# A change to a kernel

A Trainium2 kernel in Tile. Each change is traced through the code before it is run; then its result is given, and at the end why.

## The inputs

From the reference program:

~~~python
D_MODEL = 2048
BATCH = 1
SEQ = 256
DEPTH = 1
N_MEM = 256
D_MIX = 2 * D_MODEL
D_SSD = D_MIX // 2
D_SC = D_MIX - D_SSD
SSD_HEADDIM = 64
SSD_HEADS = D_SSD // SSD_HEADDIM
SSD_GROUPS = 4
SSD_STATE = 128
SSD_CONV = 4
SSD_CHUNK = 256
D_XBC = D_SSD + 2 * SSD_GROUPS * SSD_STATE
DT_MIN = 1e-3
DT_MAX = 1e-1
SC_CONV = 3
SC_GROUPS = 16
XA_HEADS = 4
XA_HEADDIM = 128
D_XA = XA_HEADS * XA_HEADDIM
D_FF = ((8 * D_MODEL + 3 * 256 - 1) // (3 * 256)) * 256
NORM_EPS = 1e-5
D_IN_PROJ = D_SSD + D_XBC + SSD_HEADS + 3 * D_SC
IN_SPLITS = [D_SSD,
             D_SSD + D_XBC,
             D_SSD + D_XBC + SSD_HEADS,
             D_SSD + D_XBC + SSD_HEADS + D_SC,
             D_SSD + D_XBC + SSD_HEADS + 2 * D_SC]
kernel_name = "hybrid_ssd_shortconv_memxattn_trunk"
~~~

The reference program's inputs, by name, type and shape:

~~~text
x: float32 [1, 256, 2048]
mem: float32 [1, 256, 2048]
norm_mix: float32 [1, 2048]
w_in: float32 [1, 2048, 11296]
ssd_conv_w: float32 [1, 4, 3072]
ssd_conv_b: float32 [1, 3072]
dt_bias: float32 [1, 32]
a_log: float32 [1, 32]
d_skip: float32 [1, 32]
ssd_norm: float32 [1, 2048]
sc_conv_w: float32 [1, 3, 2048]
sc_norm: float32 [1, 2048]
w_out: float32 [1, 4096, 2048]
mem_norm: float32 [2048]
norm_xa: float32 [1, 2048]
w_q: float32 [1, 2048, 512]
w_k: float32 [1, 2048, 512]
w_v: float32 [1, 2048, 512]
w_o: float32 [1, 512, 2048]
norm_ffn: float32 [1, 2048]
w_gate: float32 [1, 2048, 5632]
w_up: float32 [1, 2048, 5632]
w_down: float32 [1, 5632, 2048]
norm_final: float32 [2048]
~~~

## The kernel

This version passes the check below. Parts that the changes do not touch are left out, as marked.

~~~python
import concourse.bass as bass
import concourse.tile as tile
from concourse import mybir
F32 = mybir.dt.float32
F32R = mybir.dt.float32r
AF = mybir.ActivationFunctionType
ALU = mybir.AluOpType
PSUM = bass.MemoryType.PSUM
DRAM = bass.MemoryType.DRAM
T = 256
D = 2048
KT = D // 128
FF = 5632
# ... lines 14 to 19 stand in the diff
EPS = 1e-5
NEG = -3.0e38
XSCALE = 128.0 ** -0.5
_W = [("nmix", 16), ("nmem", 16), ("nxa", 16), ("nffn", 16),
      ("nssd", 16), ("nsc", 16), ("cw", 96), ("cb", 24), ("sw", 48),
      ("dsk", 16), ("dtb", 32), ("alog", 32)]
# ... lines 26 to 31 left out
SCOL = {"scu": 5152, "scb": 7200, "scc": 9248}
def mixer_groups():
    o = []
    for g in range(4):
        o += [("B", BT + g, g), ("C", CT + g, g)]
        z = [("z", ZT + t, t) for t in range(4 * g, 4 * g + 4)]
        x = [("xs", XT + t, t) for t in range(4 * g, 4 * g + 4)]
        o += z[0:2] + x[0:2] + z[2:4] + x[2:4]
    ssd = [o[i:i + 4] for i in range(0, 40, 4)]
    sc = [(k, n) for n in range(4) for k in ("scc", "scu", "scb")]
    return sc[0:2] + ssd[0:2] + [a for p in zip(sc[2:10], ssd[2:10]) for a in p] + sc[10:]
# ... lines 43 to 48 stand in the diff
        if n in SEVEN:
            plan = {2: ("g2 g3 g4 u2 u3 u4", "g5 g6 g7 u5 u6 u7"),
                    3: ("g3 g4 u3", "g5 u4 g6", "g7 u5 u6 u7")}[SEVEN[n]]
            for q, rest in enumerate(plan):
                o.append([(("g", n, q), ("u", n, q))])
                k = [(a[0], n, int(a[1])) for a in rest.split()]
                o += [[(a,) for a in k[i:i + 2]] for i in range(0, len(k), 2)]
        else:
            o += [[((m, n, c),), ((m, n, c + 1),)] for m in "gu" for c in range(0, KT // 2, 2)]
    return o
def down_units():
# ... lines 60 to 69 left out
        o.append([(a,) for a in plain[-tail:]])
    return o
def out_units():
    o, q = [], len(OUT_GAPS)
    plain = [("wo", n, c) for n in (2, 3) for c in range(q, KT)]
    for c, k in enumerate(OUT_GAPS):
        o += [[(a,) for a in plain[i:min(i + 2, k)]] for i in range(0, k, 2)]
        del plain[:k]
        o.append([(("wo", 2, c), ("wo", 3, c))])
    return o + [[(a,) for a in plain[i:i + 2]] for i in range(0, len(plain), 2)]
def order_of(units):
    return [k for u in units for part in u for k in part]
# ... lines 82 to 89 stand in the diff
    p += [(("o", n, c), 1024) for n in range(4) for c in range(2)]
    p += [(k, 1024) for k in order_of(ffn_units() + down_units())]
    return p
def trunk(tc, wst, vecs, xp, xtp, mp, mtp, wdt_in, nfin, outp):
    nc = tc.nc
    plan = stream_plan()
    index = {k: i for i, (k, _) in enumerate(plan)}
    offs, o = [], 0
    for _, w in plan:
        offs.append(o)
        o += 128 * w
    from contextlib import ExitStack
    with ExitStack() as ctx:
        E = ctx.enter_context
        cp = E(tc.tile_pool(name="const", bufs=1))
        rawp = E(tc.tile_pool(name="raw", bufs=6))
        hip = E(tc.tile_pool(name="hi", bufs=4))
        lop = E(tc.tile_pool(name="lo", bufs=4))
        sp = E(tc.tile_pool(name="slots", bufs=63))
        tp = E(tc.tile_pool(name="tmp", bufs=8))
        gtp = E(tc.tile_pool(name="gate", bufs=4))
        bp = E(tc.tile_pool(name="blocks", bufs=2))
        fp = E(tc.tile_pool(name="feat", bufs=3))
        accp = E(tc.tile_pool(name="acc", bufs=4, space=PSUM))
        mscp = E(tc.tile_pool(name="msc", bufs=4, space=PSUM))
        drp = E(tc.tile_pool(name="scr", bufs=1, space=DRAM))
        E(tc.manual_schedule(engines={mybir.EngineType.PE, mybir.EngineType.SP}))
        cnt = [0]
        def nm(s):
            cnt[0] += 1
            return f"{s}{cnt[0]}"
        def slot(shape=(128, 512), dt=F32):
            return sp.tile(list(shape), dt, tag="s", name=nm("s"))
        def tmp(shape=(128, T)):
            return tp.tile(list(shape), F32, tag="t", name=nm("t"))
        def acc():
            return accp.tile([128, 512], F32, tag="a", name=nm("a"))
        def msc():
            return mscp.tile([128, 512], F32, tag="m", name=nm("m"))
        mm = nc.tensor.matmul
        act = nc.scalar.activation
        tt = nc.vector.tensor_tensor
        ts = nc.vector.tensor_scalar
        stt = nc.vector.scalar_tensor_tensor
        gtt = nc.gpsimd.tensor_tensor
        raws, his, los = {}, {}, {}
        nload, nsplit = [0], [0]
        before = {}
        def load_to(n):
            while nload[0] < min(n, len(plan)):
                i = nload[0]
                w = plan[i][1]
                for f in before.pop(i, ()):
                    f()
                r = rawp.tile([128, 1024], F32, tag="r", name=nm("r"))
                nc.sync.dma_start(r[:, :w], wst[offs[i]:offs[i] + 128 * w].rearrange("(p n) -> p n", p=128))
# ... lines 146 to 152 stand in the diff
            a, b = slice(0, 512), slice(512, 1024)
            f = bp.tile([128, 1024], F32, tag="b", name=nm("b"))
            tt(f[:, a], g[:, a], u[:, a], ALU.add)
            tt(u[:, a], u[:, a], u[:, b], ALU.add)
            tt(f[:, b], f[:, a], u[:, b], ALU.add)
            tt(g[:, a], f[:, b], g[:, b], ALU.add)
            pair_parts[key] = []
            for x in (f[:, a], f[:, b], g[:, a]):
                h, l = slot(dt=F32R), slot(dt=F32R)
                nc.scalar.copy(h, x)
                tt(l, x, h.bitcast(F32), ALU.subtract)
                pair_parts[key].append((h, l))
        def split_to(n):
# ... lines 166 to 184 left out
        def v(name, i):
            return vec[:, VOFF[name] + i:VOFF[name] + i + 1]
# ... lines 187 to 191 left out
        def hilo(src):
            a = slot(dt=F32R)
            nc.scalar.copy(a[:, 0:T], src)
            tt(a[:, T:], src, a[:, 0:T].bitcast(F32), ALU.subtract)
            return a
# ... lines 197 to 203 left out
        def small(name):
            return cp.tile([128, 2], F32, tag=name, name=nm(name), bufs=4)
        def feature_sums(src):
            ps = flip(src)
            e = small("rv")
            n = len(src)
            with tc.high_priority():
                if n == 1:
                    nc.vector.tensor_reduce(e, ps[:, 0:T].rearrange("p (b f) -> p b f", b=2),
                                            axis=mybir.AxisListType.X, op=ALU.add)
                else:
                    nc.vector.tensor_reduce(e, ps[:, 0:n * T].rearrange("p (i b f) -> p b i f", i=n, b=2),
                                            axis=mybir.AxisListType.XY, op=ALU.add)
            return e
        def inv_rms(e, n):
            r = small("rr")
            with tc.high_priority():
                ts(e, e, 1.0 / n, EPS, ALU.mult, ALU.add)
                gtt(r, e, half[:, 0:2], op=ALU.pow)
            return r
        def bcast(r):
            ps = msc()
            for tb in range(2):
                nc.tensor.transpose(ps[:, tb * 128:tb * 128 + 128],
                                    r[:, tb:tb + 1].to_broadcast([128, 128]), ident)
            return ps
        def tok_mm(ps, key, blocks, tbs, start, stop, ks=(0, 1)):
            h, l = fin(key)
            for i in ks:
                w = slice(i * 512, i * 512 + 512)
                for tb in tbs:
                    ah, al = blocks(i, tb)
                    first = start if isinstance(start, bool) else tb in start
                    mm(ps[tb], ah, h[:, w], start=first and i == ks[0], stop=False)
                    mm(ps[tb], al, h[:, w], start=False, stop=False)
            for i in ks:
                for tb in tbs:
                    mm(ps[tb], blocks(i, tb)[0], l[:, i * 512:i * 512 + 512], start=False, stop=stop and i == ks[-1])
        def side_blocks(tiles, k0):
            def blocks(i, tb):
                a = tiles[k0 + i]
                hi, lo = a if isinstance(a, tuple) else (a[:, 0:T], a[:, T:])
                return hi[:, tb * 128:tb * 128 + 128], lo[:, tb * 128:tb * 128 + 128]
            return blocks
        def turn_blocks(src):
            t = bp.tile([128, 1024], F32, tag="b", name=nm("b"))
# ... lines 250 to 259 stand in the diff
            nc.sync.dma_start(w.rearrange("t p k -> p t k"), t.rearrange("p (t k) -> p t k", t=2))
            return w
        def get(w):
            d = fp.tile([128, 1024], F32, tag="f", name=nm("f"))
            nc.sync.dma_start(d.rearrange("p (x c) -> p x c", x=8),
                              w.rearrange("t (a i) (b c) -> (i b) (t a) c", a=4, b=4))
            return d.rearrange("p (x f j) -> p f x j", x=8, f=4)
        now = [0]
        procs = []
        ready = {}
        def step():
            alive = []
            cur = list(procs)
            procs.clear()
            for p in cur:
                try:
                    next(p)
                    alive.append(p)
                except StopIteration:
                    pass
            procs[:0] = alive
        def done(k):
            ready[k] = now[0]
# ... lines 283 to 289 stand in the diff
            split_to(last + 1)
# ... lines 291 to 297 stand in the diff
                procs.extend(post if isinstance(post, list) else [post])
            now[0] += 1
        def fin(key):
            i = index[key]
            return his[i], los.get(i)
        U = cp.tile([128, T], F32, name="U")
        ident = cp.tile([128, 128], F32, name="ident")
        half = cp.tile([128, 8], F32, name="half")
        c0 = VOFF["nmix"] + 16
        wdt = slot()
# ... lines 308 to 322 left out
        def ahead_of(i, f):
            before.setdefault(i, []).append(f)
# ... lines 325 to 334 left out
        nc.gpsimd.affine_select(out=ident, in_=U[:, 128:], pattern=[[1, 128]], compare_op=ALU.is_equal,
                                fill=0.0, base=0, channel_multiplier=-1)
        nc.gpsimd.affine_select(out=U[:, 0:128], in_=U[:, 0:128], pattern=[[1, 128]], compare_op=ALU.is_ge,
                                fill=0.0, base=0, channel_multiplier=-1)
        warm = msc()
        for _ in range(3):
            mm(warm[:, 0:T], U[:, 128:], U, start=True, stop=True)
        xn, mh = {}, {}
        scales = {}
        def prep_x(kt):
            xn[kt] = hilo_scaled(xraw[kt // 2][:, (kt % 2) * T:(kt % 2) * T + T], v("nmix", kt))
# ... lines 346 to 379 left out
        dtn = cp.tile([128, 2, H], F32, name="dtn")
        nacs = cp.tile([128, 2, H], F32, name="nacs")
        scr = drp.tile([H, 384], F32, name="acsT")
        def dt_proc():
# ... lines 384 to 396 left out
            with tc.high_priority():
                d = tmp((128, 2, H))
                nc.vector.tensor_reduce(d, ps[:, 0:T].rearrange("p (b c h) -> p b h c", b=2, c=4),
                                        axis=mybir.AxisListType.X, op=ALU.add)
                tt(d, d, scales["x"].unsqueeze(2).to_broadcast([128, 2, H]), ALU.mult)
                bias = vec[:, VOFF["dtb"]:VOFF["dtb"] + H].unsqueeze(1).to_broadcast([128, 2, H])
# ... lines 403 to 431 left out
            pt = msc()
            mm(pt[0:H, 0:T], adt[:, 0, :], U, start=True, stop=False)
            mm(pt[0:H, 128:T], adt[:, 1, :], U[:, 0:128], start=False, stop=True)
            act(nacs, ps[:, 0:2 * H].rearrange("p (b c) -> p b c", b=2), AF.Identity, scale=-1.0)
            at = slot()
            nc.scalar.copy(at[0:H, 0:T], pt[0:H, 0:T])
            nc.scalar.copy(at[0:H, T:384], pt[0:H, 128:T])
            nc.scalar.dma_start(scr, at[0:H, 0:384])
            yield from decay(0)
        procs.append(x_scales())
        procs.append(dt_proc())
        procs.append(mem_scales())
# ... lines 444 to 450 stand in the diff
            d = get(w)
            yield
            if isinstance(groups[n], tuple):
                yield from posts[groups[n][0]](groups[n][1], d)
                return
            for f, (kind, _, j) in enumerate(groups[n]):
                p = posts[kind](j, d[:, f])
                if next(p, 0) is None:
                    procs.append(p)
                if f < 3 and not (kind == "xs" and j % 2 == 0):
                    yield
        def after(k, p):
# ... lines 463 to 776 stand in the diff
            for i, (hi, lo) in enumerate(parts):
                tt(xy[:, i * w:i * w + w], hi.bitcast(F32), lo.bitcast(F32), ALU.add)
            a11, a21, a12, a22, *o = [xy[:, i * 128:i * 128 + 128] for i in range(8)]
            tt(o[0], a21, a22, ALU.subtract)
            tt(o[1], a11, o[0], ALU.subtract)
            tt(o[2], a21, a11, ALU.subtract)
            tt(o[3], a12, o[1], ALU.subtract)
            seven_a[key] = []
            if wide:
                h, l = slot(dt=F32R), slot(dt=F32R)
                nc.scalar.copy(h, xy[:, 512:])
# ... lines 788 to 796 left out
        def seven_mm(part, raw, sa, g, u, p, start, stop):
            gh, gl = fin(part[0])
            uh, ul = fin(part[1])
            t1, t2, t4 = pair_parts.pop(part[0])
            a, b = slice(0, 512), slice(512, 1024)
            for group in (((p[0], raw(0, 0), (gh[:, a], gl[:, a])), (g[0], raw(1, 0), (gh[:, b], gl[:, b]))),
                          ((p[3], sa[2], (uh[:, a], ul[:, a])), (p[1], sa[0], t1)),
                          ((p[2], sa[1], t2), (g[1], raw(1, 1), t4), (u[0], sa[3], (uh[:, b], ul[:, b])))):
                for ps, (ah, al), (bh, bl) in group:
                    mm(ps, ah, bh, start=any(ps is q for q in start), stop=False)
# ... lines 807 to 812 stand in the diff
        def wo_post(n, accs):
            add_to_res(n, accs, h1s)
            if n == 0:
                act(small("rv"), half[:, 0:2], AF.Exp)
            if n == 3:
                xa["sc"] = token_scale("xsc", h1s, XSCALE)
            yield from to_features(n, "nxa", h1g)
        def mem_pair(p):
            load_pair(mp, mraw, p)
            procs.append(after(1, mem_post(p)))
# ... lines 823 to 854 left out
        for i, parts in enumerate(units_o):
# ... lines 856 to 859 left out
            keys = [k for part in parts for k in part]
# ... lines 861 to 875 left out
        def heads(accs, r, dst, steps=(1, 1, 1)):
            t = turn_blocks(scaled(accs, r))
            yield from wait(steps[0])
            w = put(t)
            yield from wait(steps[1])
            d = get(w)
            yield from wait(steps[2])
# ... lines 883 to 892 left out
        for m, tiles in (("k", mh), ("q", h1g)):
# ... lines 894 to 947 left out
        def park(n):
            yield from wait(12)
# ... lines 950 to 969 left out
        def ahead(key, n=2):
# ... lines 971 to 1049 left out
        for i, parts in enumerate(ffn_units()):
# ... lines 1051 to 1072 left out
        gain = []
# ... lines 1074 to 1166 left out
        for i, parts in enumerate(units):
            if len(parts[0]) == 2 and parts[0][0] != ("d", 0, 0):
                sums_at.setdefault(max(0, i - 2), []).append(parts[0][0])
        for i, parts in enumerate(units):
# ... lines 1171 to 1222 left out
    groups = []
# ... lines 1224 to 1235 left out
    for key, w in plan:
# ... lines 1237 to 1253 left out
    part = {
        "nmix": _cols(g["norm_mix"][0]), "nmem": _cols(g["mem_norm"]), "nxa": _cols(_turned(g["norm_xa"][0])),
        "nffn": _cols(_rest_turned(g["norm_ffn"][0])), "nssd": _cols(g["ssd_norm"][0]),
        "nsc": _cols(_quads(g["sc_norm"][0])), "cw": _cols(g["ssd_conv_w"][0].T), "cb": _cols(g["ssd_conv_b"][0]),
        "sw": _cols(_quads(g["sc_conv_w"][0].T)), "dsk": _cols(np.repeat(g["d_skip"][0], 64)),
        "dtb": np.broadcast_to(g["dt_bias"][0], (128, H)), "alog": np.broadcast_to(g["a_log"][0], (128, H)),
# ... lines 1260 to 1288 left out
~~~

## The check

Each version is built for the chip and then run in the instruction-level simulator with its race detector on. The run must end, and the outputs must be finite and agree with the reference within bounds. A version can fail by a data race, a semaphore race, a deadlock, NaN or inf, wrong values, a read of memory that it has not written, or a refusal by the build. The simulator fills memory that was never written with NaN and refuses most reads of bytes that still belong to an earlier tile. Tile gives a tile its slot at its first write; tiles of one tag take their slots in the order in which the code first writes them, while other ready work may be reordered; a deadlock over slots is found when the kernel is built.

## Change 1, to the kernel above

~~~diff
--- before.py
+++ after.py
@@ -14,6 +14,7 @@
 FT = FF // 128
 FN = FF // 512
 SEVEN = {n: 3 if n < 10 else 2 for n in range(1, 11)}
+IN_SEVEN = range(2, 14, 2)
 OUT_GAPS = (2, 5, 4, 5)
 GAPS = {0: (2, 4, 5, 4, 5, 4), 2: (2, 3, 2, 3, 2, 3, 2, 3)}
 H = 32
@@ -43,6 +44,17 @@
 def out_order():
     late = (6, 7, 14, 15)
     return ([(n, c) for n in range(2) for c in range(KT) if c not in late] + [(n, c) for n in range(2) for c in late])
+def in_units():
+    o = []
+    for n in range(2, 22, 2):
+        g, u = [[("in", n + i, c) for c in range(KT // 2)] for i in range(2)]
+        if n in IN_SEVEN:
+            o += [[(g[0], u[0])], [(g[2],)], [(g[1], u[1])]]
+            k = g[3:] + u[2:]
+        else:
+            k = g + u
+        o += [[(a,) for a in k[i:i + 2]] for i in range(0, len(k), 2)]
+    return o
 def ffn_units():
     o = [[((m, 0, c),)] for h in range(2) for m in "gu" for c in range(4 * h, 4 * h + 4)]
     for n in range(1, FN):
@@ -82,8 +94,7 @@
 def stream_plan():
     p = [(("a0",), 512), (("b0",), 512)]
     p += [(("ab", kt), 1024) for kt in range(1, KT)]
-    for n in range(2, 22):
-        p += [(("in", n, c), 1024) for c in range(KT // 2)]
+    p += [(k, 1024) for k in order_of(in_units())]
     p += [(("wo", n, c), 1024) for n, c in out_order()]
     p += [(k, 1024) for k in order_of(out_units())]
     p += [((m, c), 1024) for m in "kqv" for c in range(KT // 2)]
@@ -146,7 +157,8 @@
                 raws[i] = r
                 nload[0] += 1
         held, pair_parts = {}, {}
-        second_of = {part[1]: part[0] for u in out_units() + ffn_units() + down_units() for part in u if len(part) == 2}
+        second_of = {part[1]: part[0] for u in in_units() + out_units() + ffn_units() + down_units()
+                     for part in u if len(part) == 2}
         first_of = set(second_of.values())
         def pair_sums(key, u):
             g = held.pop(key)
@@ -250,10 +262,15 @@
             for tb in range(2):
                 nc.vector.transpose(t[:, tb * 512:tb * 512 + 512], src[tb])
             return t
-        def scaled(accs, r):
+        def scaled(accs, r, adds=None):
             o = [slot() for _ in range(2)]
             for tb in range(2):
-                act(o[tb], accs[tb], AF.Identity, scale=r[:, tb:tb + 1])
+                src = accs[tb]
+                if adds is not None:
+                    c, op = adds[tb]
+                    tt(o[tb], src, c, op)
+                    src = o[tb]
+                act(o[tb], src, AF.Identity, scale=r[:, tb:tb + 1])
             return o
         def put(t):
             w = drp.tile([2, 128, 512], F32, tag="w", name=nm("w"), bufs=2)
@@ -283,7 +300,7 @@
         def is_ready(k):
             return ready.get(k, 1 << 30) < now[0]
         AHEAD = 6
-        def unit(parts, post=None):
+        def unit(parts, post=None, steps=True):
             first = [index[k] for k in parts[0][0]]
             last = max([index[k] for ks, _ in parts for k in ks])
             load_to(last + AHEAD - 1)
@@ -291,7 +308,8 @@
             for i, (ks, fn) in enumerate(parts):
                 fn()
                 if i == 0:
-                    step()
+                    if steps:
+                        step()
                     split_to(last + 3)
             load_to(last + AHEAD)
             if post is not None:
@@ -444,7 +462,7 @@
         posts = {}
         groups = mixer_groups()
         def group_post(n, accs):
-            t = turn_blocks(scaled(accs, scales["x"]))
+            t = turn_blocks(scaled(accs, scales["x"], in_corr.pop(n, None)))
             yield
             w = put(t)
             yield
@@ -463,314 +481,9 @@
             for _ in range(k):
                 yield
             yield from p
-        def first_unit(kt):
-            def part(key, o, ps):
-                tok_mm(ps, key, side_blocks(xn, kt - o), (0, 1), kt == 0, kt == KT - 1, (o,))
-            def loads():
-                if kt + 2 < KT:
-                    prep_x(kt + 2)
-            if kt == 0:
-                unit([([("a0",)], lambda: (part(("a0",), 0, first[0]), loads())),
-                      ([("b0",)], lambda: part(("b0",), 0, first[1]))])
-            else:
-                key = ("ab", kt)
-                unit([([key], lambda: (part(key, 0, first[0]), part(key, 1, first[1]), loads()))],
-                     [group_post(0, first[0]), after(2, group_post(1, first[1]))] if kt == KT - 1 else None)
-        first = [[f(), f()] for f in (acc, msc)]
-        with tc.manual_schedule(engines={mybir.EngineType.Activation, mybir.EngineType.DVE}):
-            prep_x(0)
-            split_to(1)
-            split_to(2)
-            prep_x(1)
-        for kt in range(KT):
-            first_unit(kt)
-        ys = {}
-        decs = {}
-        def decay(g):
-            h0 = 8 * g
-            full, part = [], []
-            decs[g] = full, part
-            for i in range(4):
-                t = slot()
-                nc.scalar.dma_start(t.rearrange("p (h l) -> p h l", h=2),
-                                  scr[h0 + 2 * i:h0 + 2 * i + 2, 0:T].unsqueeze(0).to_broadcast([128, 2, T]))
-                full.append(t)
-                if i % 2 == 0:
-                    t = slot()
-                    k = h0 + 2 * i
-                    nc.scalar.dma_start(t.rearrange("p (h l) -> p h l", h=4),
-                                      scr[k:k + 4, T:384].unsqueeze(0).to_broadcast([128, 4, 128]))
-                    part.append(t)
-            for i in range(4):
-                t = full[i].rearrange("p (h l) -> p h l", h=2)
-                nc.gpsimd.affine_select(out=t[:, :, 0:128], in_=t[:, :, 0:128], pattern=[[0, 2], [1, 128]],
-                                        compare_op=ALU.is_ge, fill=NEG, base=0, channel_multiplier=-1)
-                if i % 2 == 0:
-                    t = part[i // 2].rearrange("p (h l) -> p h l", h=4)
-                    nc.gpsimd.affine_select(out=t, in_=t, pattern=[[0, 4], [1, 128]],
-                                            compare_op=ALU.is_ge, fill=NEG, base=0, channel_multiplier=-1)
-            yield
-            yield
-            for i in range(4):
-                yield
-                for h in range(2):
-                    b = nacs[:, :, h0 + 2 * i + h]
-                    t = full[i][:, h * T:h * T + T]
-                    act(t, t, AF.Exp, bias=b[:, 0:1])
-                    t = part[i // 2][:, (i % 2) * T + h * 128:(i % 2) * T + h * 128 + 128]
-                    act(t, t, AF.Exp, bias=b[:, 1:2])
-                done(("dec", g, i))
-        cbs = {}
-        bct = {}
-        def runs(a):
-            return a.rearrange("p (x j) -> p x j", x=8)
-        def conv_post(src, ct, dst, key):
-            u = tmp()
-            nc.scalar.copy(runs(u), src)
-            a = tmp()
-            act(a, u, AF.Identity, bias=v("cb", ct), scale=v("cw", 4 * ct + 3))
-            for k in (2, 1, 0):
-                d = 3 - k
-                stt(a[:, d:], u[:, 0:T - d], v("cw", 4 * ct + k), a[:, d:], ALU.mult, ALU.add)
-            act(dst, a, AF.Silu)
-            done(key)
-        def b_post(g, src):
-            bct[g] = slot()
-            conv_post(src, 16 + g, bct[g][:, 0:T], ("B", g))
-            return
-            yield
-        def c_post(g, src):
-            conv_post(src, 20 + g, bct[g][:, T:], ("C", g))
-            yield
-            yield
-            yield
-            cb = msc()
-            bt, ct = bct[g][:, 0:T], bct[g][:, T:]
-            mm(cb[:, 0:T], bt[:, 0:128], ct, start=True, stop=True)
-            mm(cb[:, T:384], bt[:, 128:], ct[:, 128:], start=True, stop=True)
-            cs = slot()
-            nc.scalar.copy(cs[:, 0:384], cb[:, 0:384])
-            full, part = decs[g]
-            for i in range(4):
-                yield
-                while not is_ready(("dec", g, i)):
-                    yield
-                t = full[i].rearrange("p (h l) -> p h l", h=2)
-                tt(t, t, cs[:, 0:T].unsqueeze(1).to_broadcast([128, 2, T]), ALU.mult)
-                t = part[i // 2][:, (i % 2) * T:(i % 2) * T + T].rearrange("p (h l) -> p h l", h=2)
-                tt(t, t, cs[:, T:384].unsqueeze(1).to_broadcast([128, 2, 128]), ALU.mult)
-                done(("S", g, i))
-        yzs = {}
-        def xs_post(g, j, src):
-            t = 4 * g + j
-            xs = slot()
-            conv_post(src, t, xs[:, 0:T], ("xs", t))
-            yield
-            yield
-            yield
-            pt = msc()
-            for tb in range(2):
-                nc.tensor.transpose(pt[:, tb * 128:tb * 128 + 128], xs[:, tb * 128:tb * 128 + 128], ident)
-            yield
-            xd = xs[:, T:].rearrange("p (b h f) -> p b h f", b=2, h=2)
-            tt(xd, pt[:, 0:T].rearrange("p (b h f) -> p b h f", b=2, h=2),
-               dtn[:, :, 2 * t:2 * t + 2].unsqueeze(3).to_broadcast([128, 2, 2, 64]), ALU.mult)
-            done(("xd", t))
-            yield
-            while not is_ready(("S", g, j | 1)):
-                yield
-            yield
-            full, part = decs[g]
-            yp = msc()
-            f = full[j]
-            q = part[j // 2]
-            qo = (j % 2) * 256
-            for i in range(2):
-                mm(yp[64 * i:64 * i + 64, 0:T], xd[:, 0, i, :], f[:, i * T:i * T + T], start=True, stop=False)
-            for i in range(2):
-                mm(yp[64 * i:64 * i + 64, 128:T], xd[:, 1, i, :], q[:, qo + i * 128:qo + i * 128 + 128],
-                   start=False, stop=True)
-            yield
-            yz = xs[:, 0:T]
-            stt(yz, xs[:, 0:T], v("dsk", t), yp[:, 0:T], ALU.mult, ALU.add)
-            while not is_ready(("z", t)):
-                yield
-            tt(yz, yz, szs[t], ALU.mult)
-            yzs[t] = yz
-            if g not in sst:
-                sst[g] = slot()[:, 0:T]
-                act(sst[g], yz, AF.Square)
-            else:
-                sq = tmp()
-                act(sq, yz, AF.Square)
-                tt(sst[g], sst[g], sq, ALU.add)
-            done(("yz", t))
-            if j == 3:
-                yield
-                yield from norm_group([(yzs[4 * g + i], v("nssd", 4 * g + i), 4 * g + i) for i in range(4)],
-                                      lambda a: feature_sums([a]), sst[g], 512, ("ssd", g))
-        def norm_group(items, sums, sq, n, key):
-            r = inv_rms(sums(sq), n)
-            yield
-            yield
-            rb = bcast(r)
-            yield
-            for src, gain, dst in items:
-                y = tmp()
-                stt(y, src, gain, rb[:, 0:T], ALU.mult, ALU.mult)
-                a = hilo(y)
-                ys[dst] = a[:, 0:T], a[:, T:]
-                if dst % 2:
-                    yield
-            done(key)
-        sst = {}
-        szs = {}
-        def z_post(t, src):
-            sz = slot()[:, 0:T]
-            act(runs(sz), src, AF.Silu)
-            szs[t] = sz
-            done(("z", t))
-            return
-            yield
-        scc, scv = {}, {}
-        def pair(a):
-            return a, a.rearrange("p (f x j) -> p f x j", f=2, x=8)
-        def scc_post(n, src):
-            scc[n] = src
-            return
-            yield
-        def scu_post(n, src):
-            c = scc.pop(n)
-            scv[n] = [slot() for _ in range(2)]
-            for i in range(2):
-                u, ur = pair(gtp.tile([128, 512], F32, tag="g", name=nm("u")))
-                tt(ur, src[:, 2 * i:2 * i + 2], c[:, 2 * i:2 * i + 2], ALU.mult)
-                yield
-                for f in range(2):
-                    j = 4 * n + 2 * i + f
-                    a, b = scv[n][i][:, f * T:f * T + T], u[:, f * T:f * T + T]
-                    ts(a, b, v("sw", 3 * j + 2), None, ALU.mult)
-                    for k in (1, 0):
-                        d = 2 - k
-                        stt(a[:, d:], b[:, 0:T - d], v("sw", 3 * j + k), a[:, d:], ALU.mult, ALU.add)
-                yield
-        def scb_post(n, src):
-            sq = []
-            for i in range(2):
-                a, ar = pair(scv[n][i])
-                tt(ar, ar, src[:, 2 * i:2 * i + 2], ALU.mult)
-                q = gtp.tile([128, 512], F32, tag="g", name=nm("q"))
-                act(q, a, AF.Square)
-                sq.append(q)
-            yield
-            tt(sq[0], sq[0], sq[1], ALU.add)
-            s = tmp()
-            tt(s, sq[0][:, 0:T], sq[0][:, T:], ALU.add)
-            t = tmp()
-            nc.vector.transpose(t, s)
-            e = cp.tile([128, 8], F32, tag="ge", name=nm("ge"), bufs=2)
-            nc.vector.tensor_reduce(e, runs(t), axis=mybir.AxisListType.X, op=ALU.add)
-            ts(e, e, 1.0 / 128, EPS, ALU.mult, ALU.add)
-            r = cp.tile([128, 8], F32, tag="gr", name=nm("gr"), bufs=2)
-            gtt(r, e, half, op=ALU.pow)
-            yield
-            rb = tmp()
-            nc.vector.transpose(runs(rb), r.unsqueeze(2).to_broadcast([128, 8, 32]))
-            for i in range(2):
-                y = gtp.tile([128, 512], F32, tag="g", name=nm("y"))
-                for f in range(2):
-                    c = slice(f * T, f * T + T)
-                    stt(y[:, c], scv[n][i][:, c], v("nsc", 4 * n + 2 * i + f), rb, ALU.mult, ALU.mult)
-                hi, lo = slot(dt=F32R), slot(dt=F32R)
-                nc.scalar.copy(hi, y)
-                tt(lo, y, hi.bitcast(F32), ALU.subtract)
-                for f in range(2):
-                    c = slice(f * T, f * T + T)
-                    ys[16 + 4 * n + 2 * i + f] = hi[:, c], lo[:, c]
-                yield
-        posts.update({"B": b_post, "C": c_post, "z": z_post, "scc": scc_post, "scu": scu_post, "scb": scb_post,
-                      "xs": lambda t, src: xs_post(t // 4, t % 4, src)})
-        def in_units(n, accs, cs):
-            for c in cs:
-                unit([([("in", n, k)], lambda k=k: tok_mm(accs, ("in", n, k), side_blocks(xn, 2 * k), (0, 1),
-                                                        k == 0, k == KT // 2 - 1)) for k in (c, c + 1)],
-                     group_post(n, accs) if c == KT // 2 - 2 else None)
-        for n in range(2, len(groups)):
-            for one in [] if isinstance(groups[n], tuple) else groups[n]:
-                if one[0] == "B" and one[2] > 0:
-                    procs.append(decay(one[2]))
-            in_units(n, [acc(), acc()], range(0, KT // 2, 2))
-        res = [[None] * 4 for _ in range(2)]
-        def load_res(tb, n):
-            res[tb][n] = slot()
-            nc.sync.dma_start(res[tb][n], xtp[tb][:, n * 512:n * 512 + 512])
-        for n in range(4):
-            for tb in range(2):
-                ahead_of(index[("wo", n, 10 + 2 * tb)], lambda tb=tb, n=n: load_res(tb, n))
-        def add_to_res(n, accs, sums):
-            for tb in range(2):
-                h = res[tb][n]
-                tt(h, accs[tb], h, ALU.add)
-                j = gtp.tile([128, 512], F32, tag="g", name=nm("j"))
-                act(j, h, AF.Square, accum_out=sums[:, tb, n:n + 1])
-        def gained(src, gain, t):
-            a = slot(dt=F32R)
-            hi, lo = a[:, 0:T], a[:, T:]
-            if len(src.shape) == 3:
-                hi, lo = [o.rearrange("p (x j) -> p x j", x=8) for o in (hi, lo)]
-            act(hi, src, AF.Identity, scale=v(gain, t))
-            stt(lo, src, v(gain, t), hi.bitcast(F32), ALU.mult, ALU.subtract)
-            return a
-        def wait(k):
-            for _ in range(k):
-                yield
-        def to_features(n, gain, dst, steps=(1, 1, 1)):
-            if steps is None:
-                for i in range(2):
-                    ps = msc()
-                    for f in (2 * i, 2 * i + 1):
-                        for tb in range(2):
-                            nc.tensor.transpose(ps[:, (f % 2) * T + tb * 128:(f % 2) * T + tb * 128 + 128],
-                                                res[tb][n][:, f * 128:f * 128 + 128], ident)
-                    for f in (2 * i, 2 * i + 1):
-                        dst[4 * n + f] = gained(ps[:, (f % 2) * T:(f % 2) * T + T], gain, 4 * n + f)
-                return
-            t = turn_blocks([res[tb][n] for tb in range(2)])
-            yield from wait(steps[0])
-            w = put(t)
-            yield from wait(steps[1])
-            d = get(w)
-            yield from wait(steps[2])
-            for f in range(4):
-                dst[4 * n + f] = gained(d[:, f], gain, 4 * n + f)
-        def token_scale(name, sums, factor=None):
-            e = small("rv")
-            with tc.high_priority():
-                nc.vector.tensor_reduce(e, sums, axis=mybir.AxisListType.X, op=ALU.add)
-            r = inv_rms(e, D)
-            out = cp.tile([128, 2], F32, name=name)
-            ts(out, r, 1.0 if factor is None else factor, None, ALU.mult)
-            return out
+        in_corr = {}
         shared, seven_a = {}, {}
         corr = {}
-        def p_post(n, p, first=None):
-            x, y = [fp.tile([128, 1024], F32, tag="f", name=nm("f")) for _ in range(2)]
-            c11, c21, c12, c22 = x[:, 0:512], x[:, 512:], y[:, 0:512], y[:, 512:]
-            nc.scalar.copy(c11, p[0])
-            tt(c22, p[2], c11, ALU.subtract)
-            tt(c12, p[1], c22, ALU.add)
-            tt(c21, p[3], c22, ALU.add)
-            tt(c22, p[1], c21, ALU.add)
-            corr[n] = {("g", 0): (c11, ALU.add), ("g", 1): (c21, ALU.subtract),
-                       ("u", 0): (c12, ALU.add), ("u", 1): (c22, ALU.add)}
-            if first is not None:
-                for i, m in enumerate("gu"):
-                    for tb in range(2):
-                        c, op = corr[n][m, tb]
-                        h = res[tb][first + i]
-                        tt(h, h, c, op)
-            return
-            yield
         def token_sums(key, parts, wide=False):
             xy = fp.tile([128, 1024], F32, tag="f", name=nm("f"))
             w = 512 // len(parts)
@@ -807,6 +520,340 @@
                     mm(ps, al, bh, start=False, stop=False)
                 for ps, (ah, al), (bh, bl) in group:
                     mm(ps, ah, bl, start=False, stop=any(ps is q for q in stop))
+        def first_unit(kt):
+            def part(key, o, ps):
+                tok_mm(ps, key, side_blocks(xn, kt - o), (0, 1), kt == 0, kt == KT - 1, (o,))
+            def loads():
+                if kt + 2 < KT:
+                    prep_x(kt + 2)
+            if kt == 0:
+                unit([([("a0",)], lambda: (part(("a0",), 0, first[0]), loads())),
+                      ([("b0",)], lambda: part(("b0",), 0, first[1]))])
+            else:
+                key = ("ab", kt)
+                unit([([key], lambda: (part(key, 0, first[0]), part(key, 1, first[1]), loads()))],
+                     [group_post(0, first[0]), after(2, group_post(1, first[1]))] if kt == KT - 1 else None)
+        first = [[f(), f()] for f in (acc, msc)]
+        with tc.manual_schedule(engines={mybir.EngineType.Activation, mybir.EngineType.DVE}):
+            prep_x(0)
+            split_to(1)
+            split_to(2)
+            prep_x(1)
+        for kt in range(KT):
+            first_unit(kt)
+            if kt in (8, 10):
+                c = kt // 2 - 4
+                token_sums(("in", c), [(xn[2 * c + k][:, 0:T], xn[2 * c + k][:, T:]) for k in range(2)], True)
+        ys = {}
+        decs = {}
+        def decay(g):
+            h0 = 8 * g
+            full, part = [], []
+            decs[g] = full, part
+            for i in range(4):
+                t = slot()
+                nc.scalar.dma_start(t.rearrange("p (h l) -> p h l", h=2),
+                                  scr[h0 + 2 * i:h0 + 2 * i + 2, 0:T].unsqueeze(0).to_broadcast([128, 2, T]))
+                full.append(t)
+                if i % 2 == 0:
+                    t = slot()
+                    k = h0 + 2 * i
+                    nc.scalar.dma_start(t.rearrange("p (h l) -> p h l", h=4),
+                                      scr[k:k + 4, T:384].unsqueeze(0).to_broadcast([128, 4, 128]))
+                    part.append(t)
+            for i in range(4):
+                t = full[i].rearrange("p (h l) -> p h l", h=2)
+                nc.gpsimd.affine_select(out=t[:, :, 0:128], in_=t[:, :, 0:128], pattern=[[0, 2], [1, 128]],
+                                        compare_op=ALU.is_ge, fill=NEG, base=0, channel_multiplier=-1)
+                if i % 2 == 0:
+                    t = part[i // 2].rearrange("p (h l) -> p h l", h=4)
+                    nc.gpsimd.affine_select(out=t, in_=t, pattern=[[0, 4], [1, 128]],
+                                            compare_op=ALU.is_ge, fill=NEG, base=0, channel_multiplier=-1)
+            yield
+            yield
+            for i in range(4):
+                yield
+                for h in range(2):
+                    b = nacs[:, :, h0 + 2 * i + h]
+                    t = full[i][:, h * T:h * T + T]
+                    act(t, t, AF.Exp, bias=b[:, 0:1])
+                    t = part[i // 2][:, (i % 2) * T + h * 128:(i % 2) * T + h * 128 + 128]
+                    act(t, t, AF.Exp, bias=b[:, 1:2])
+                done(("dec", g, i))
+        cbs = {}
+        bct = {}
+        def runs(a):
+            return a.rearrange("p (x j) -> p x j", x=8)
+        def conv_post(src, ct, dst, key):
+            u = tmp()
+            nc.scalar.copy(runs(u), src)
+            a = tmp()
+            act(a, u, AF.Identity, bias=v("cb", ct), scale=v("cw", 4 * ct + 3))
+            for k in (2, 1, 0):
+                d = 3 - k
+                stt(a[:, d:], u[:, 0:T - d], v("cw", 4 * ct + k), a[:, d:], ALU.mult, ALU.add)
+            act(dst, a, AF.Silu)
+            done(key)
+        def b_post(g, src):
+            bct[g] = slot()
+            conv_post(src, 16 + g, bct[g][:, 0:T], ("B", g))
+            return
+            yield
+        def c_post(g, src):
+            conv_post(src, 20 + g, bct[g][:, T:], ("C", g))
+            yield
+            yield
+            yield
+            cb = msc()
+            bt, ct = bct[g][:, 0:T], bct[g][:, T:]
+            mm(cb[:, 0:T], bt[:, 0:128], ct, start=True, stop=True)
+            mm(cb[:, T:384], bt[:, 128:], ct[:, 128:], start=True, stop=True)
+            cs = slot()
+            nc.scalar.copy(cs[:, 0:384], cb[:, 0:384])
+            full, part = decs[g]
+            for i in range(4):
+                yield
+                while not is_ready(("dec", g, i)):
+                    yield
+                t = full[i].rearrange("p (h l) -> p h l", h=2)
+                tt(t, t, cs[:, 0:T].unsqueeze(1).to_broadcast([128, 2, T]), ALU.mult)
+                t = part[i // 2][:, (i % 2) * T:(i % 2) * T + T].rearrange("p (h l) -> p h l", h=2)
+                tt(t, t, cs[:, T:384].unsqueeze(1).to_broadcast([128, 2, 128]), ALU.mult)
+                done(("S", g, i))
+        yzs = {}
+        def xs_post(g, j, src):
+            t = 4 * g + j
+            xs = slot()
+            conv_post(src, t, xs[:, 0:T], ("xs", t))
+            yield
+            yield
+            yield
+            pt = msc()
+            for tb in range(2):
+                nc.tensor.transpose(pt[:, tb * 128:tb * 128 + 128], xs[:, tb * 128:tb * 128 + 128], ident)
+            yield
+            xd = xs[:, T:].rearrange("p (b h f) -> p b h f", b=2, h=2)
+            tt(xd, pt[:, 0:T].rearrange("p (b h f) -> p b h f", b=2, h=2),
+               dtn[:, :, 2 * t:2 * t + 2].unsqueeze(3).to_broadcast([128, 2, 2, 64]), ALU.mult)
+            done(("xd", t))
+            yield
+            while not is_ready(("S", g, j | 1)):
+                yield
+            yield
+            full, part = decs[g]
+            yp = msc()
+            f = full[j]
+            q = part[j // 2]
+            qo = (j % 2) * 256
+            for i in range(2):
+                mm(yp[64 * i:64 * i + 64, 0:T], xd[:, 0, i, :], f[:, i * T:i * T + T], start=True, stop=False)
+            for i in range(2):
+                mm(yp[64 * i:64 * i + 64, 128:T], xd[:, 1, i, :], q[:, qo + i * 128:qo + i * 128 + 128],
+                   start=False, stop=True)
+            yield
+            yz = xs[:, 0:T]
+            stt(yz, xs[:, 0:T], v("dsk", t), yp[:, 0:T], ALU.mult, ALU.add)
+            while not is_ready(("z", t)):
+                yield
+            tt(yz, yz, szs[t], ALU.mult)
+            yzs[t] = yz
+            if g not in sst:
+                sst[g] = slot()[:, 0:T]
+                act(sst[g], yz, AF.Square)
+            else:
+                sq = tmp()
+                act(sq, yz, AF.Square)
+                tt(sst[g], sst[g], sq, ALU.add)
+            done(("yz", t))
+            if j == 3:
+                yield
+                yield from norm_group([(yzs[4 * g + i], v("nssd", 4 * g + i), 4 * g + i) for i in range(4)],
+                                      lambda a: feature_sums([a]), sst[g], 512, ("ssd", g))
+        def norm_group(items, sums, sq, n, key):
+            r = inv_rms(sums(sq), n)
+            yield
+            yield
+            rb = bcast(r)
+            yield
+            for src, gain, dst in items:
+                y = tmp()
+                stt(y, src, gain, rb[:, 0:T], ALU.mult, ALU.mult)
+                a = hilo(y)
+                ys[dst] = a[:, 0:T], a[:, T:]
+                if dst % 2:
+                    yield
+            done(key)
+        sst = {}
+        szs = {}
+        def z_post(t, src):
+            sz = slot()[:, 0:T]
+            act(runs(sz), src, AF.Silu)
+            szs[t] = sz
+            done(("z", t))
+            return
+            yield
+        scc, scv = {}, {}
+        def pair(a):
+            return a, a.rearrange("p (f x j) -> p f x j", f=2, x=8)
+        def scc_post(n, src):
+            scc[n] = src
+            return
+            yield
+        def scu_post(n, src):
+            c = scc.pop(n)
+            scv[n] = [slot() for _ in range(2)]
+            for i in range(2):
+                u, ur = pair(gtp.tile([128, 512], F32, tag="g", name=nm("u")))
+                tt(ur, src[:, 2 * i:2 * i + 2], c[:, 2 * i:2 * i + 2], ALU.mult)
+                yield
+                for f in range(2):
+                    j = 4 * n + 2 * i + f
+                    a, b = scv[n][i][:, f * T:f * T + T], u[:, f * T:f * T + T]
+                    ts(a, b, v("sw", 3 * j + 2), None, ALU.mult)
+                    for k in (1, 0):
+                        d = 2 - k
+                        stt(a[:, d:], b[:, 0:T - d], v("sw", 3 * j + k), a[:, d:], ALU.mult, ALU.add)
+                yield
+        def scb_post(n, src):
+            sq = []
+            for i in range(2):
+                a, ar = pair(scv[n][i])
+                tt(ar, ar, src[:, 2 * i:2 * i + 2], ALU.mult)
+                q = gtp.tile([128, 512], F32, tag="g", name=nm("q"))
+                act(q, a, AF.Square)
+                sq.append(q)
+            yield
+            tt(sq[0], sq[0], sq[1], ALU.add)
+            s = tmp()
+            tt(s, sq[0][:, 0:T], sq[0][:, T:], ALU.add)
+            t = tmp()
+            nc.vector.transpose(t, s)
+            e = cp.tile([128, 8], F32, tag="ge", name=nm("ge"), bufs=2)
+            nc.vector.tensor_reduce(e, runs(t), axis=mybir.AxisListType.X, op=ALU.add)
+            ts(e, e, 1.0 / 128, EPS, ALU.mult, ALU.add)
+            r = cp.tile([128, 8], F32, tag="gr", name=nm("gr"), bufs=2)
+            gtt(r, e, half, op=ALU.pow)
+            yield
+            rb = tmp()
+            nc.vector.transpose(runs(rb), r.unsqueeze(2).to_broadcast([128, 8, 32]))
+            for i in range(2):
+                y = gtp.tile([128, 512], F32, tag="g", name=nm("y"))
+                for f in range(2):
+                    c = slice(f * T, f * T + T)
+                    stt(y[:, c], scv[n][i][:, c], v("nsc", 4 * n + 2 * i + f), rb, ALU.mult, ALU.mult)
+                hi, lo = slot(dt=F32R), slot(dt=F32R)
+                nc.scalar.copy(hi, y)
+                tt(lo, y, hi.bitcast(F32), ALU.subtract)
+                for f in range(2):
+                    c = slice(f * T, f * T + T)
+                    ys[16 + 4 * n + 2 * i + f] = hi[:, c], lo[:, c]
+                yield
+        posts.update({"B": b_post, "C": c_post, "z": z_post, "scc": scc_post, "scu": scu_post, "scb": scb_post,
+                      "xs": lambda t, src: xs_post(t // 4, t % 4, src)})
+        def in_post(n, p):
+            c11, c22, c12 = [slot() for _ in range(3)]
+            nc.scalar.copy(c11, p[0])
+            tt(c22, p[2], c11, ALU.subtract)
+            tt(c12, p[1], c22, ALU.add)
+            tt(c22, p[3], c22, ALU.add)
+            in_corr[n] = (c11, ALU.add), (c22, ALU.subtract)
+            in_corr[n + 1] = (c12, ALU.add), (c22, ALU.add)
+        iaccs = {}
+        def in_mm(part):
+            _, n, c = part[0]
+            if len(part) == 2:
+                g, u, p = iaccs[n], iaccs[n + 1], shared["in", n]
+                seven_mm(part, side_blocks(xn, 2 * c), seven_a["in", c], g, u, p,
+                         p + [g[0], g[1], u[0]] if c == 0 else [], p if c == 1 else [])
+                return
+            tok_mm(iaccs[n], part[0], side_blocks(xn, 2 * c), (0, 1), c == 0, c == KT // 2 - 1)
+        for parts in in_units():
+            keys = [k for part in parts for k in part]
+            for _, n, c in keys:
+                if n not in iaccs:
+                    iaccs[n] = [acc(), acc()]
+                    if len(parts[0]) == 2 and n % 2:
+                        q = [msc() for _ in range(3)]
+                        shared["in", n - 1] = [q[0], iaccs[n][1], q[1], q[2]]
+                if c == 2:
+                    for one in [] if isinstance(groups[n], tuple) else groups[n]:
+                        if one[0] == "B" and one[2] > 0:
+                            procs.append(decay(one[2]))
+            _, n, c = keys[-1]
+            quiet = len(parts[0]) == 2 or len(parts) == 1 and c == 2
+            post = [group_post(k[1], iaccs[k[1]]) for k in keys if k[2] == KT // 2 - 1]
+            unit([(list(part), lambda part=part: in_mm(part)) for part in parts], post or None, not quiet)
+            if len(parts[0]) == 2 and c == 1:
+                in_post(n - 1, shared["in", n - 1])
+        res = [[None] * 4 for _ in range(2)]
+        def load_res(tb, n):
+            res[tb][n] = slot()
+            nc.sync.dma_start(res[tb][n], xtp[tb][:, n * 512:n * 512 + 512])
+        for n in range(4):
+            for tb in range(2):
+                ahead_of(index[("wo", n, 10 + 2 * tb)], lambda tb=tb, n=n: load_res(tb, n))
+        def add_to_res(n, accs, sums):
+            for tb in range(2):
+                h = res[tb][n]
+                tt(h, accs[tb], h, ALU.add)
+                j = gtp.tile([128, 512], F32, tag="g", name=nm("j"))
+                act(j, h, AF.Square, accum_out=sums[:, tb, n:n + 1])
+        def gained(src, gain, t):
+            a = slot(dt=F32R)
+            hi, lo = a[:, 0:T], a[:, T:]
+            if len(src.shape) == 3:
+                hi, lo = [o.rearrange("p (x j) -> p x j", x=8) for o in (hi, lo)]
+            act(hi, src, AF.Identity, scale=v(gain, t))
+            stt(lo, src, v(gain, t), hi.bitcast(F32), ALU.mult, ALU.subtract)
+            return a
+        def wait(k):
+            for _ in range(k):
+                yield
+        def to_features(n, gain, dst, steps=(1, 1, 1)):
+            if steps is None:
+                for i in range(2):
+                    ps = msc()
+                    for f in (2 * i, 2 * i + 1):
+                        for tb in range(2):
+                            nc.tensor.transpose(ps[:, (f % 2) * T + tb * 128:(f % 2) * T + tb * 128 + 128],
+                                                res[tb][n][:, f * 128:f * 128 + 128], ident)
+                    for f in (2 * i, 2 * i + 1):
+                        dst[4 * n + f] = gained(ps[:, (f % 2) * T:(f % 2) * T + T], gain, 4 * n + f)
+                return
+            t = turn_blocks([res[tb][n] for tb in range(2)])
+            yield from wait(steps[0])
+            w = put(t)
+            yield from wait(steps[1])
+            d = get(w)
+            yield from wait(steps[2])
+            for f in range(4):
+                dst[4 * n + f] = gained(d[:, f], gain, 4 * n + f)
+        def token_scale(name, sums, factor=None):
+            e = small("rv")
+            with tc.high_priority():
+                nc.vector.tensor_reduce(e, sums, axis=mybir.AxisListType.X, op=ALU.add)
+            r = inv_rms(e, D)
+            out = cp.tile([128, 2], F32, name=name)
+            ts(out, r, 1.0 if factor is None else factor, None, ALU.mult)
+            return out
+        def p_post(n, p, first=None):
+            x, y = [fp.tile([128, 1024], F32, tag="f", name=nm("f")) for _ in range(2)]
+            c11, c21, c12, c22 = x[:, 0:512], x[:, 512:], y[:, 0:512], y[:, 512:]
+            nc.scalar.copy(c11, p[0])
+            tt(c22, p[2], c11, ALU.subtract)
+            tt(c12, p[1], c22, ALU.add)
+            tt(c21, p[3], c22, ALU.add)
+            tt(c22, p[1], c21, ALU.add)
+            corr[n] = {("g", 0): (c11, ALU.add), ("g", 1): (c21, ALU.subtract),
+                       ("u", 0): (c12, ALU.add), ("u", 1): (c22, ALU.add)}
+            if first is not None:
+                for i, m in enumerate("gu"):
+                    for tb in range(2):
+                        c, op = corr[n][m, tb]
+                        h = res[tb][first + i]
+                        tt(h, h, c, op)
+            return
+            yield
         h1g = {}
         h1s = cp.tile([128, 2, 4], F32, name="h1s")
         xa = {}
~~~

### Trace

1. Hunks in order.
- `IN_SEVEN` = 2, 4, ..., 12: a constant.
- `in_units()`: stream order for groups 2..21.
- `stream_plan`: uses that order for offsets in `wst`.
- `second_of`: adds the input pairs, so `pair_sums` takes tag "b" and six "s" slots for each.
- `scaled(accs, r, adds)`: optional correction before the scale.
- `unit(..., steps=True)`: `step()` can be skipped.
- `group_post`: passes `in_corr.pop(n, None)`.
- Large hunk: `p_post`, `first_unit` and the mixer code move below `token_sums`/`seven_mm`; new `token_sums(("in", c), ...)` at kt 8 and 10, new `in_post`, `in_mm` and driving loop. It touches tags "a" (4 PSUM banks), "m" (4 banks), "s" (63 slots) and "f" (3).

2. Stream order. For n=2: g=("in",2,c), u=("in",3,c). Units are (g0,u0), g2, (g1,u1), then k = g3..g7,u2..u7, 11 keys: g3g4, g5g6, g7u2, u3u4, u5u6, u7. All 16 keys appear once. For n=14..20, 16 keys in 8 units. Host packing walks `for key, w in plan`; its body is left out, but the width stays 1024 and the key set is unchanged. No count differs.

3. Is any name used before it exists? `in_corr`, `shared`, `seven_a` and `corr` are set before the first unit runs. `token_sums` and `seven_mm` stand before `for kt in range(KT)`. The nested `in_units(n, accs, cs)` is gone, so `in_units()` in `second_of` resolves to the module function. `p_post` uses `res`, set above it. Names are sound.

4. `token_sums` at kt=8: c = 0, parts xn[0], xn[1]; at kt=10: c = 1, xn[2], xn[3]. All four were prepared by `prep_x` long before. With w=256, the blocks are a11 (k0,tb0), a21 (k0,tb1), a12, a22, each 128 wide; o takes the other four. The layout matches `raw(i, tb)`.

5. Algebra of the shared bank. At key ("in",3,0), `shared["in", 2] = [q[0], iaccs[3][1], q[1], q[2]]`, so p[1] is u[1]. At c=0 the start list is p + g0, g1, u0: seven distinct banks, each started at its first matmul. `in_post` gives c22' = p2 - p0, c12 = p1 + c22', then c22 = p3 + c22'. The correction for u[1] adds c22 only, and p1 already sits in u[1]; the old form was p1 + c21. Equal. The subtraction for g[1] uses the same c21. Later `tok_mm` calls for n=3 have c≥2, so start is False and u[1] keeps p1. Values agree.

6. New operands. `in_post` reads at most one PSUM tensor in each Vector instruction (p[2] with SBUF c11, p[1] with c22). `scaled` adds accs (PSUM) with c (SBUF) into an SBUF slot. Legal.

7. Weight buffers. Unit (g0,u0): `split_to(last + 3)` splits g2 and g1, making four hi tiles with g0 and u0, equal to bufs=4. Unit g2 then splits u1 and g3, reusing released tiles. Raw loads reach index last+5 at the end of a unit and so reuse last-1, already split. No blockage there.

8. PSUM demand at the first pair. `first = [[f(), f()] for f in (acc, msc)]` holds two "a" banks and two "m" banks. They are read only by `scaled(accs, scales["x"], ...)` in `group_post(0, ...)` and `group_post(1, ...)`. At kt=15 these generators are only appended: `procs.extend(...)` is the last action of `unit`, after its `step()`. Question: does a `step()` run before the next banks are needed?

9. First trips of the new loop.
- Trip 0, parts (g0,u0): `quiet` is True because `len(parts[0]) == 2`. No step. `seven_mm` first writes q0 (p0), g0, q2 (p3), u1 (p1), q1 (p2), g1, u0. In tag "a", first[0][0], first[0][1], g0 and u1 make four banks; g1 is the fifth tile. In tag "m", two banks of first[1] plus q0 and q2 make four, and q1 is the fifth. Both wait for readers of `first`.
- Trip 1, g2: `len(parts) == 1 and c == 2`, quiet. No step. `pair_sums` for (g1,u1) takes six "s" slots.
- Trip 2, (g1,u1): quiet. No step. Then `in_post(2, ...)` first writes slots c11, c22, c12 by reading p[0], p[2], p[1].
- Trip 3, (g3,g4): `step()` runs at last, and `group_post(0)` starts; its `o = [slot() ...]` is written by `act(o[tb], ...)`. `group_post(1)` comes two steps later still.

10. Can the reader of first[0] be scheduled early? The Activation engine is not in manual order here, so lateness in the text alone is no fault. However, the readers' outputs are tiles of tag "s", and tiles of one tag get their first write in code order. The `o` tiles come after c11 of `in_post`. So `nc.scalar.copy(c11, p[0])` must go first, whatever number of the 63 slots is free.

11. Closing the chain. c11 needs p[0] after the matmuls of trips 0 and 2. PE is under `manual_schedule`, so trip 2 stands behind the trip 0 write of g1, and before it the write of q1. That write of g1 needs a bank of tag "a", released only when `act(o[tb], first[0][tb])` has run. That act needs its `o` slot, whose first write stands behind c11. The cycle is: g1 bank, read of first[0], slot order, c11, seven_mm of c=1, g1 bank. Nothing printed breaks it: the post is a generator and does no work when created.

12. Does it recur? At n=4, `group_post(3, iaccs[3])` is appended in the unit of u7, and the next three units are quiet. iaccs[3] holds two "a" banks while iaccs[4] and iaccs[5] want four. The same cycle stands there, independent of `first`. In the old loop each group took only two new banks and `step()` ran after the first part, so four sufficed.

13. Remaining places. Groups 14..21 use whole steps: two banks, step in the first unit. `decay` is appended at c == 2 for each group that holds a `B` entry with `one[2] > 0`, before that group's post. The total of "s" slots cannot be formed from the printed lines.

14. Weighing. Values, names, operand rules and stream order hold. The bank cycle at the first pair is met on every schedule, since it rests on the PE order, four "a" banks and the slot order of tag "s". It would be found when the kernel is built, as a deadlock over slots, before any value is computed.

Verdict before the run: it deadlocks (chance of passing: 10 in 100).

### Result

The version deadlocked.

~~~text
DeadlockException: Deadlock detected!
Tile h141_690 (needed by I-692, InstTensorCopy from kernel.py::191) is waiting for a slot of tag 'h' of pool 'hi' (bufs=4); all of that tag's slots are held by h114_586, h125_622, h127_626, h137_661.
Tile m122_597 (needed by I-613, InstMatmult from kernel.py::519) is waiting for a slot of tag 'm' of pool 'msc' (bufs=4); all of that tag's slots are held by m121_596, m123_598, m12_126, m13_127.
Tile r165_780 (needed by I-781, InstDMACopy from kernel.py::156) is waiting for a slot of tag 'r' of pool 'raw' (bufs=6); all of that tag's slots are held by r124_599, r129_630, r139_665, r140_667, r145_698, r149_707.
If the tiles on a line above must be live at the same time, raise bufs= for their tag or give some of them another tag.
  line 1332, in kernel: build(nc, {n: a.shape for n, a in arrays.items()})
  line 1324, in build: with tile.TileContext(nc) as tc:
~~~

## Why change 1 failed

Another version passed the same check. Against the failing version:

~~~diff
--- before.py
+++ after.py
@@ -14,7 +14,7 @@
 FT = FF // 128
 FN = FF // 512
 SEVEN = {n: 3 if n < 10 else 2 for n in range(1, 11)}
-IN_SEVEN = range(2, 14, 2)
+IN_SEVEN = ()
 OUT_GAPS = (2, 5, 4, 5)
 GAPS = {0: (2, 4, 5, 4, 5, 4), 2: (2, 3, 2, 3, 2, 3, 2, 3)}
 H = 32
~~~

The fault is a cycle through PSUM slots. `first = [[f(), f()] for f in (acc, msc)]` leaves two "m" banks (m12, m13) for `group_post(1, first[1])` to read, under `after(2, ...)`. The first pair writes q0 and q2, which fill the four banks, then needs q1. This is m122, refused to the InstMatmult I-613.

The units (g0,u0), g2 and (g1,u1) are all `quiet`, so no `step()` runs. The readers of `first` are traced only after `in_post(2, ...)`. Their outputs are "s" tiles, which come after c11, c22 and c12 in first-write order. `nc.scalar.copy(c11, p[0])` needs the pair's last matmuls, and PE, in manual order, stands at the write of q1.

The rule comes from the checker's terms: tiles of one tag are first written in code order. The message names the four held "m" banks but not the "s" link, which is therefore likely. The waits for h141 and r165 follow from the stopped PE.

`IN_SEVEN = ()` removes every input pair: no q banks, no `in_post`, no quiet unit. `step()` runs in each unit and each group takes two "a" banks. That truly removes the cycle, by giving up the input pairs.

On a chip. The build stops while the instructions are being ordered, so no program exists and nothing reaches a chip.

The trace in hindsight. The forecast was right. Steps 8 to 11 decided it, with the readers of `first` traced behind c11 and PE in fixed order.

Step 11 closes the cycle on "g1 bank". By step 9's own order q1 is written before g1, so PE stops at the fifth "m" tile, m122, held up by `first[1]`; tag "a" does not appear in the message. Step 14 repeats the slip when it rests the cycle on 'four "a" banks': the banks that stop the build are the four of tag "m".

Step 7 is false: "Unit g2 then splits u1 and g3". With g2 at index 19, `split_to(last + 3)` stops before 22, so only u1 (21) is added. Its "No blockage there" holds only while PE moves; h141 does wait behind four held "hi" tiles, as a consequence.

Step 12's second cycle, at n=4, was never reached; the passing version has no pairs there. The values in step 5 are not run for the pairs.

To carry over. When a change makes one unit write more PSUM tiles and skips the steps that trace the readers of earlier banks, count the banks of each tag in PE order, and check whether those readers' output tiles come later in their tag than a tile that needs the blocked matmuls.
